# A change to a kernel

A Trainium2 kernel in raw Bass. Each change is traced through the code before it is run; then its result is given, and at the end why.

## The inputs

From the reference program:

~~~python
D_MODEL = 2048
BATCH = 1
SEQ = 256
DEPTH = 2
CHUNK = 64
N_MIXERS = 3
NORM_EPS = 1e-6
NEG = -1e30
D_FF = -(-8 * D_MODEL // (3 * 256)) * 256
CONV_WIDTH = 31
MLA_HEADS = D_MODEL // 128
Q_LORA_RANK = 512
KV_LORA_RANK = 512
QK_NOPE_DIM = 128
QK_ROPE_DIM = 64
V_HEAD_DIM = 128
MLA_ROPE_THETA = 10000.0
Q_BLOCK = 128
SWA_HEAD_DIM = 64
SWA_HEADS = D_MODEL // SWA_HEAD_DIM
SWA_KV_HEADS = SWA_HEADS // 8
WINDOW = 128
WINDOW_CHUNKS = WINDOW // CHUNK
SWA_ROPE_THETA = 150000.0
N_CONV_LAYERS = len(range(0, DEPTH, N_MIXERS))
N_MLA_LAYERS = len(range(1, DEPTH, N_MIXERS))
N_SWA_LAYERS = len(range(2, DEPTH, N_MIXERS))
kernel_name = 'hybrid_chunk_causal_conv_mla_swa_encoder'
~~~

The reference program's inputs, by name, type and shape:

~~~text
x: float32 [1, 256, 2048]
positions: int32 [1, 256]
attn_norm_g: float32 [2, 2048]
ffn_norm_g: float32 [2, 2048]
final_norm_g: float32 [2048]
conv_w_pw1: float32 [1, 2048, 4096]
conv_b_pw1: float32 [1, 4096]
conv_w_dw: float32 [1, 31, 2048]
conv_b_dw: float32 [1, 2048]
conv_ln_g: float32 [1, 2048]
conv_ln_b: float32 [1, 2048]
conv_w_pw2: float32 [1, 2048, 2048]
conv_b_pw2: float32 [1, 2048]
mla_w_dq: float32 [1, 2048, 512]
mla_q_norm_g: float32 [1, 512]
mla_w_uq: float32 [1, 512, 3072]
mla_w_dkv: float32 [1, 2048, 576]
mla_kv_norm_g: float32 [1, 512]
mla_w_ukv: float32 [1, 512, 4096]
mla_w_o: float32 [1, 2048, 2048]
swa_w_qkv: float32 [0, 2048, 2560]
swa_b_qkv: float32 [0, 2560]
swa_sinks: float32 [0, 32]
swa_w_o: float32 [0, 2048, 2048]
swa_b_o: float32 [0, 2048]
ffn_w_gate: float32 [2, 2048, 5632]
ffn_w_up: float32 [2, 2048, 5632]
ffn_w_down: float32 [2, 5632, 2048]
~~~

## The kernel

This version passes the check below. Parts that the changes do not touch are left out, as marked.

~~~python
from contextlib import ExitStack
import numpy as np
import concourse.bass as bass
from concourse import mybir
from concourse.alu_op_type import AluOpType as ALU
F32 = mybir.dt.float32
F32R = mybir.dt.float32r
I32 = mybir.dt.int32
ACT = mybir.ActivationFunctionType
AX = mybir.AxisListType
P = 128
D = 2048
S = 256
TT = S // P
KT = D // P
DFF = 5632
CH = 512
# ... lines 18 to 22 left out
TAPS = 31
HALO = TAPS - 1
CC = D // CH
CM = CH // P
HALVES = 2 * CC
# ... lines 28 to 30 left out
NOPE = 128
ROPE = 64
VD = 128
LORA = 512
LT = LORA // P
QH = NOPE + ROPE
KVH = NOPE + VD
# ... lines 38 to 40 left out
FC = DFF // CH
G_PW1 = 0
G_PW2 = G_PW1 + 2 * CC * KG
G_FFN0 = G_PW2 + CC * KG
G_DQ = G_FFN0 + 3 * FC * KG
G_DKV = G_DQ + KG
G_KR = G_DKV + KG
G_ATT = G_KR + 1
G_WO = G_ATT + 2 * PAIRS
# ... lines 50 to 55 stand in the diff
TURN_PIECES = 5
def turn_pieces():
    q = 10 ** 59 * 2 ** (TURN_BITS * TURN_PIECES) // (2 * PI_DIGITS)
# ... lines 59 to 63 left out
def encoder(nc, x, positions, attn_norm_g, ffn_norm_g, final_norm_g, conv_w_pw1, conv_b_pw1, conv_w_dw,
            conv_b_dw, conv_ln_g, conv_ln_b, conv_w_pw2, conv_b_pw2, mla_w_dq, mla_q_norm_g, mla_w_uq,
            mla_w_dkv, mla_kv_norm_g, mla_w_ukv, mla_w_o, ffn_w_gate, ffn_w_up, ffn_w_down, inv_freq, out):
    ctx = ExitStack()
    with ctx:
        def sb(name, shape, dt=F32):
            return ctx.enter_context(nc.sbuf_tensor(name, shape, dt))
        def sem(name):
            return ctx.enter_context(nc.semaphore(name))
        resid = sb("resid", [P, TT, D])
        ytmp = sb("ytmp", [P, TT, D])
# ... lines 75 to 77 left out
        x_lo = sb("x_lo", [P, KT, S], F32R)
        raw = sb("raw", [P, RING, GK * CH])
        w_hi = sb("w_hi", [P, RING, GK * CH], F32R)
        with nc.sbuf_tensor("below_diag", [P, 2, GK * CH], F32):
            with nc.sbuf_tensor("diag_last", [P, 2, PE_TAPS_LAST, P], F32) as diag_last:
                pass
        w_lo = sb("w_lo", [P, RING, GK * CH], F32R)
        a_hi = sb("a_hi", [P, 2, LT, S], F32R)
        a_lo = sb("a_lo", [P, 2, LT, S], F32R)
        row_bc = sb("row_bc", [P, D])
        scratch = sb("scratch", [P, 3584])
        ident = sb("ident", [P, P])
# ... lines 90 to 95 stand in the diff
        cosT = sb("cosT", [P, S])
        sinT = sb("sinT", [P, S])
        freq = sb("freq", [P, 1])
        stat = sb("stat", [P, 2])
        rstd = sb("rstd", [P, 2])
        newton = sb("newton", [P, 2])
        bn = sb("bn", [P, TT, HALVES, 6])
        mv = sb("mv", [P, TT, 2])
        shift = sb("shift", [P, TT])
        nmax = sb("nmax", [P, 4])
        esum = sb("esum", [P, 4])
        erec = sb("erec", [P, 4])
        ps = ctx.enter_context(nc.psum_tensor("ps", [P, 8, 512], F32))
        vec_row = scratch[0:R_ALL, 1024:1024 + P]
        bias1_row = scratch[0:2 * KT, 1024 + P:1024 + 2 * P]
        tap_row = scratch[0:4 * TAPS, 1024 + 2 * P:1024 + 6 * P].rearrange("p (q c) -> p q c", q=4)
        ang, a_top, a_low, frac, turns, whole, pos_f, pos_i = [scratch[:, S * n:S * n + S] for n in range(8)]
        vbuf = scratch[:, 0:CM * (S + HALO)].rearrange("p (m s) -> p m s", m=CM)
        o = CM * (S + HALO)
        acc = scratch[:, o:o + CM * S].rearrange("p (m s) -> p m s", m=CM)
        glu_sig = scratch[:, o + CM * S:o + 2 * CM * S].rearrange("p (m s) -> p m s", m=CM)
        z_buf, z_sig, z_act = [scratch[:, 1024 * n:1024 * n + 1024].rearrange("p (b f) -> p b f", b=2)
                               for n in range(3)]
        ff_sig = scratch[:, 0:1024].rearrange("p (t f) -> p t f", t=TT)
        ff_h = scratch[:, 1024:2048].rearrange("p (t f) -> p t f", t=TT)
        qT = scratch[:, 0:512].rearrange("p (a s) -> p a s", a=2)
# ... lines 122 to 128 stand in the diff
        mask = ytmp[:, 1, 1280:1664]
        rope_a = ytmp[:, 0, 1024:1280]
        rope_b = ytmp[:, 0, 1280:1536]
        lat_junk = ytmp[:, 0, 1024:1536]
        swap = ytmp[:, 1, 1792:1920]
        twice = ytmp[0:ROPE, 0, 1536:1664]
        swap_twice = ytmp[0:ROPE, 0, 1664:1792]
        k_raw = ytmp[0:ROPE, 0, 1792:2048]
        rstd_rows = ytmp[:, 0, 1792:2048].rearrange("p (t c) -> p t c", t=TT)
        c_q = ytmp[:, :, 0:LORA]
        c_kv = ytmp[:, :, LORA:2 * LORA]
        out_t = out[0].rearrange("(t p) d -> p t d", p=P)
        def hi32(ap):
            return ap.bitcast(F32)
# ... lines 143 to 148 stand in the diff
        hi_done = sem("hi_done")
        lo_dve = sem("lo_dve")
        group_used = sem("group_used")
        consts = sem("consts")
# ... lines 153 to 157 left out
        sq_act = sem("sq_act")
        rstd_ready = sem("rstd_ready")
        y_act = sem("y_act")
        y_dve = sem("y_dve")
# ... lines 162 to 166 left out
        glu_sig_done = sem("glu_sig_done")
        glu_done = sem("glu_done")
        conv_step = sem("conv_step")
# ... lines 170 to 175 stand in the diff
        out_added = sem("out_added")
        ff_sig_done = sem("ff_sig_done")
        ff_h_done = sem("ff_h_done")
# ... lines 179 to 181 left out
        lat_tr = sem("lat_tr")
        kr_raw_done = sem("kr_raw_done")
        kr_twice = sem("kr_twice")
# ... lines 185 to 190 stand in the diff
        qk_done = sem("qk_done")
        v_done = sem("v_done")
        scored = sem("scored")
# ... lines 194 to 204 left out
        def val(n0, i=None, per=0):
            return n0 if i is None else i * per + n0
        def wait_lo(eng, g, i=None, per=0):
            eng.wait_ge(lo_dve, val(g - G_PW2 + 1, i, per))
        def norm_counts(n):
            return KT * (n - 1)
        def small_inputs():
            def rows(v):
                return v.rearrange("(t p) -> t p", p=P)
            return [(vec_row[R_ATTN:R_ATTN + 32, :], attn_norm_g.rearrange("l (t p) -> (l t) p", p=P)),
                    (vec_row[R_FFN:R_FFN + 32, :], ffn_norm_g.rearrange("l (t p) -> (l t) p", p=P)),
# ... lines 216 to 223 stand in the diff
            def load(src, g, i=None, per=0, cols=CH, tiles=GK):
                slot = g % RING
                if g < G_PW2 + RING:
                    sp.wait_ge(group_used, g - RING + 1)
                else:
                    wait_lo(sp, g - RING, i, per)
                sp.dma_start(raw[:, slot, 0:tiles * cols].rearrange("p (k n) -> p k n", k=tiles),
                             src).then_inc(raw_in[slot], LANDED)
# ... lines 232 to 238 stand in the diff
            def pw1_loads(s):
                for j in range(KG):
                    g = G_PW1 + KG * s + j
                    slot = g % RING
                    if g >= RING:
                        sp.wait_ge(group_used, g - RING + 1)
# ... lines 245 to 257 stand in the diff
                with sp.Fori(0, CC - 1) as i:
                    for j in range(KG):
                        load(tile_rows(w, slice(GK * j, GK * j + GK), bass.ds(i * CH + CH, CH)), g0 + KG + j, i, KG)
            square_loads(conv_w_pw2[0], G_PW2)
            def ffn_loads(l, g0):
                wg, wu, wd = ffn_w_gate[l], ffn_w_up[l], ffn_w_down[l]
                def up(g, c, i=None, per=0):
                    base = 0 if i is None else i * CH
                    for n, w in ((0, wg), (1, wu)):
                        for j in range(KG):
                            load(tile_rows(w, slice(GK * j, GK * j + GK), bass.ds(base + CH * c, CH)),
# ... lines 269 to 285 left out
            def pair_loads(g, h, i=None, per=0, step=0):
                base = 0 if i is None else i * step
                slot = g % RING
                wait_lo(sp, g - RING, i, per)
                dst = raw[:, slot, 0:LT * 2 * QH].rearrange("p (k n) -> p k n", k=LT)
# ... lines 291 to 305 left out
            for t in range(TT):
                sp.wait_ge(rows_dve, t + 1)
                sp.dma_start(out_t[:, t, D // 2:], ytmp[:, t, D // 2:]).then_inc(stored, 16)
            sp.wait_ge(stored, 16 * 2 * TT)
        @block.gpsimd
        def _(pool):
            pool.memset(ident[:, :], 0.0).then_inc(consts, 1)
# ... lines 313 to 319 stand in the diff
            pool.tensor_scalar(swap2[:, :, 0:half], eye[:, :, half:ROPE], -1.0, None, ALU.mult).then_inc(swaps, 1)
            pool.tensor_copy(swap2[:, :, half:ROPE], eye[:, :, 0:half]).then_inc(swaps, 1)
            pool.wait_ge(swaps, 2)
            for n in range(2):
                pool.tensor_copy(twice[:, ROPE * n:ROPE * n + ROPE], ident[0:ROPE, 0:ROPE]).then_inc(swaps, 1)
                pool.tensor_copy(swap_twice[:, ROPE * n:ROPE * n + ROPE], swap[0:ROPE, 0:ROPE]).then_inc(swaps, 1)
# ... lines 326 to 330 left out
            for idx, (n, t) in enumerate(FINAL):
                pool.wait_ge(out_added, ADDED[5] + TT * CC * (FC - 1) + idx + 1)
                pool.tensor_tensor(ytmp[:, t, CH * n:CH * n + CH], resid[:, t, CH * n:CH * n + CH],
# ... lines 334 to 342 stand in the diff
            def hi(g, i=None, per=0):
                slot = g % RING
                act.wait_ge(raw_in[slot], val(LANDED * (g // RING + 1), i, LANDED * per // RING))
                if g >= G_PW2 + RING:
                    act.wait_ge(group_used, val(g - RING + 1, i, per))
                act.activation(w_hi[:, slot, :], raw[:, slot, :], ACT.Copy).then_inc(hi_done, 1)
# ... lines 349 to 356 stand in the diff
                    act.activation(ytmp[:, 0, CH * n:CH * n + CH], resid[:, 0, CH * n:CH * n + CH], ACT.Copy,
                                   scale=rstd[:, 0:1]).then_inc(y_act, 1)
                act.wait_ge(vec_done, 1)
                for b in range(0, KT // 2, 2):
                    act.wait_ge(x_tr, b + 1)
                    for k in (2 * b, 2 * b + 1):
                        act.activation(x_f[:, k, :], ps[:, b, S * (k % 2):S * (k % 2) + S], ACT.Copy,
                                       scale=vec_col[:, gain + k:gain + k + 1]).then_inc(xf_act, 1)
            def chunk_hi(norm, n, gain):
                for kk in range(GK):
# ... lines 367 to 369 left out
                    act.activation(x_hi[:, k, :], ps[:, TBANK[norm][n] + kk // 2, S * (kk % 2):S * (kk % 2) + S],
                                   ACT.Copy, scale=vec_col[:, gain + k:gain + k + 1]).then_inc(xhi_done, 1)
            def norm(norm, gain, done=0):
# ... lines 373 to 375 left out
                act.activation(ytmp[:, 0, :], resid[:, 0, :], ACT.Square, accum_out=stat[:, 0:1]).then_inc(sq_act, 1)
            first_norm(R_ATTN)
            act.wait_ge(vec_done, 3)
            for mm in range(2):
                for w in range(PE_TAPS_LAST):
                    act.activation(diag_last[:, mm, w, :], ident[:, :], ACT.Copy,
                                   scale=tap_col[:, w, KT - 2 + mm:KT - 1 + mm]).then_inc(diag_done, 1)
# ... lines 383 to 389 left out
                    act.activation(glu_sig[:, 2 * u + mm, :], ps[:, 2 * u + 1, S * mm:S * mm + S], ACT.Sigmoid,
                                   bias=bias1_col[:, col:col + 1]).then_inc(glu_sig_done, 1)
# ... lines 392 to 397 stand in the diff
                gate_sigmoid(s)
                if s > 0:
# ... lines 400 to 402 left out
            gate_sigmoid(HALVES - 1)
            rows_out(HALVES - 2)
            hi(G_PW2 + 2)
            hi(G_PW2 + 3)
            rows_out(HALVES - 1)
            act.wait_ge(rstd_ready, 2)
            for c in range(CC):
                act.activation(ytmp[:, 0, CH * c:CH * c + CH], ytmp[:, 0, CH * c:CH * c + CH], ACT.Identity,
                               bias=shift[:, 0:1], scale=rstd[:, 0:1]).then_inc(y_act, 1)
            def gain_and_sigmoid(b):
                act.wait_ge(x_tr, XT[1] + b + 1)
                if b >= 2:
                    act.wait_ge(z_act_done, b - 1)
                for kk in range(2):
                    k = 2 * b + kk
                    act.activation(z_buf[:, b % 2, S * kk:S * kk + S], ps[:, b, S * kk:S * kk + S], ACT.Identity,
                                   bias=vec_col[:, R_LNB + k:R_LNB + k + 1],
                                   scale=vec_col[:, R_LNG + k:R_LNG + k + 1]).then_inc(z_done, 1)
# ... lines 421 to 438 left out
            def ffn(l, g0):
                hi(g0 + 3)
                def gate_sig(used, i=None):
                    for t in range(TT):
                        act.wait_ge(group_used, val(used, i, 12))
                        act.activation(ff_sig[:, t, :], ps[:, t, :], ACT.Sigmoid,
                                       scale=rstd[:, t:t + 1]).then_inc(ff_sig_done, 1)
                def hidden(c0, i=None):
                    for b in range(2):
                        act.wait_ge(ff_tr, val(2 * (FC * l + c0) + b + 1, i, 2))
# ... lines 449 to 452 left out
                act.wait_ge(rstd_ready, RSTD[(2, 5)[l]])
# ... lines 454 to 518 left out
            def pair_exp(h, i=None):
                for a in range(2):
                    for q, (lo_, hi_) in enumerate(((0, P), (P, 3 * P))):
                        act.wait_ge(max_done, val(4 * h + 2 * a + q + 1, i, 8))
                        act.activation(prob[:, a, lo_:hi_], prob[:, a, lo_:hi_], ACT.Exp,
                                       bias=nmax[:, 2 * a + q:2 * a + q + 1],
                                       accum_out=esum[:, 2 * a + q:2 * a + q + 1]).then_inc(exp_done, 1)
# ... lines 526 to 542 left out
            for idx, (n, t) in enumerate(FINAL):
                act.wait_ge(out_added, ADDED[5] + TT * CC * (FC - 1) + idx + 1)
                act.wait_ge(sq_act, SQ[5] + idx)
                act.activation(ff_sig[:, t, :], resid[:, t, CH * n:CH * n + CH], ACT.Square,
                               accum_out=ssq[:, t, n:n + 1]).then_inc(sq_act, 1)
                if (n, t) in TILE_END:
                    act.wait_ge(scaled_g, idx + 1)
                    act.wait_ge(rstd_ready, RSTD[6] + t)
                    act.activation(ytmp[:, t, 0:D // 2], ytmp[:, t, 0:D // 2], ACT.Copy,
                                   scale=rstd[:, t:t + 1]).then_inc(rows_act, 1)
                    act.wait_ge(rows_act, t + 1)
                    act.dma_start(out_t[:, t, 0:D // 2], ytmp[:, t, 0:D // 2]).then_inc(stored, 16)
        @block.vector
        def _(dve):
            links = [0]
            def link(ins):
                links[0] += 1
                ins.then_inc(chain, 1)
                dve.wait_ge(chain, links[0])
            def lo(g, i=None, per=0):
                dve.wait_ge(hi_done, val(g - G_PW2 + 1, i, per))
                dve.tensor_tensor(w_lo[:, g % RING, :], raw[:, g % RING, :], hi32(w_hi[:, g % RING, :]),
                                  ALU.subtract).then_inc(lo_dve, 1)
            def inv_sqrt(root=rstd, c=slice(0, TT)):
                link(dve.tensor_scalar(newton[:, c].bitcast(I32), stat[:, c].bitcast(I32), 1, None, ALU.logical_shift_right))
                link(dve.tensor_scalar(root[:, c].bitcast(I32), newton[:, c].bitcast(I32), -1.0, float(0x5F3759DF),
                                       ALU.mult, ALU.add))
                for step in range(3):
                    link(dve.scalar_tensor_tensor(newton[:, c], root[:, c], -0.5, root[:, c], ALU.mult, ALU.mult))
                    link(dve.tensor_tensor(newton[:, c], newton[:, c], stat[:, c], ALU.mult))
                    last = dve.scalar_tensor_tensor(root[:, c], newton[:, c], 1.5, root[:, c], ALU.add, ALU.mult)
                    if step < 2:
                        link(last)
                return last
            def mean_square(n, width):
                dve.wait_ge(sq_act, n)
                link(dve.tensor_scalar(stat[:, :], stat[:, :], 1.0 / width, EPS, ALU.mult, ALU.add))
            def chunk_lo(norm, n, gain):
                for kk in range(GK):
# ... lines 582 to 584 left out
                    dve.scalar_tensor_tensor(x_lo[:, k, :], ps[:, TBANK[norm][n] + kk // 2, S * (kk % 2):S * (kk % 2) + S],
                                             vec_col[:, gain + k:gain + k + 1], hi32(x_hi[:, k, :]),
                                             ALU.mult, ALU.subtract).then_inc(xlo_done, 1)
            def square_sum(norm):
                link(dve.tensor_tensor_reduce(out=ytmp[:, 1, :], in0=resid[:, 1, :], in1=resid[:, 1, :], scale=1.0,
                                              scalar=0.0, op0=ALU.mult, op1=ALU.add, accum_out=stat[:, 1:2]))
# ... lines 591 to 602 stand in the diff
                                      None, ALU.mult).then_inc(y_dve, 1)
                dve.wait_ge(vec_t, 1)
                dve.tensor_copy(vec_col[:, :], ps[:, 6, 0:R_ALL]).then_inc(vec_done, 1)
# ... lines 606 to 608 left out
                for b in range(1, KT // 2, 2):
                    dve.wait_ge(x_tr, b + 1)
                    for k in (2 * b, 2 * b + 1):
                        dve.tensor_scalar(x_f[:, k, :], ps[:, b, S * (k % 2):S * (k % 2) + S],
                                          vec_col[:, gain + k:gain + k + 1], None, ALU.mult).then_inc(xf_dve, 1)
# ... lines 614 to 618 left out
            dve.wait_ge(x_in[1], 16)
            first_norm(R_ATTN)
            dve.wait_ge(bias2_in, 16)
            dve.wait_ge(y_act, CC)
            dve.wait_ge(y_dve, CC)
            for t in range(TT):
                dve.tensor_tensor(resid[:, t, :], resid[:, t, :], row_bc[:, :], ALU.add).then_inc(out_added, 1)
            dve.memset(vbuf[:, :, 0:HALO], 0.0).then_inc(conv_step, 1)
            def conv_half(s):
# ... lines 628 to 630 left out
                for mm in range(2):
                    m, tile = 2 * u + mm, 2 * s + mm
                    dve.wait_ge(glu_sig_done, tile + 1)
                    dve.scalar_tensor_tensor(vbuf[:, m, HALO:], ps[:, 2 * u, S * mm:S * mm + S],
                                             bias1_col[:, tile:tile + 1], glu_sig[:, m, :],
                                             ALU.add, ALU.mult).then_inc(glu_done, 1)
                if s >= 2:
                    dve.wait_ge(conv_tr, TT * (s - 1))
                for w in range(w0, TAPS):
                    if s == HALVES - 2 and w == TAPS - 8:
                        lo(G_PW2)
                    for mm in range(2):
                        m, tile = 2 * u + mm, 2 * s + mm
                        if w == w0:
                            dve.wait_ge(glu_done, tile + 1)
                            dve.tensor_scalar(acc[:, m, :], vbuf[:, m, w:w + S], tap_col[:, w, tile:tile + 1],
                                              vec_col[:, R_BDW + tile:R_BDW + tile + 1],
                                              ALU.mult, ALU.add).then_inc(conv_step, 1)
                            continue
                        dve.wait_ge(conv_step, 1 + DVE_STEPS * s + 2 * (w - w0) + mm - 1)
                        dve.scalar_tensor_tensor(acc[:, m, :], vbuf[:, m, w:w + S], tap_col[:, w, tile:tile + 1],
                                                 acc[:, m, :], ALU.mult, ALU.add).then_inc(conv_step, 1)
                if s > 0:
# ... lines 654 to 665 stand in the diff
            link(inv_sqrt())
            dve.scalar_tensor_tensor(shift[:, :], mv[:, :, 0], -1.0, rstd[:, :], ALU.mult, ALU.mult).then_inc(rstd_ready, 1)
            for c in range(CC):
                dve.tensor_scalar(ytmp[:, 1, CH * c:CH * c + CH], ytmp[:, 1, CH * c:CH * c + CH], mv[:, 1, 0:1],
                                  rstd[:, 1:2], ALU.subtract, ALU.mult).then_inc(y_dve, 1)
            def silu(b):
                dve.wait_ge(z_sig_done, b + 1)
                if b >= 2:
                    dve.wait_ge(xlo_done, norm_counts(1) + 2 * b - 2)
                dve.tensor_tensor(z_act[:, b % 2, :], z_buf[:, b % 2, :], z_sig[:, b % 2, :],
                                  ALU.mult).then_inc(z_act_done, 1)
# ... lines 677 to 683 left out
                                  ALU.subtract).then_inc(xlo_done, 2)
                if b % 2 == 0 and b // 2 < KG - 1:
                    lo(G_PW2 + b // 2 + 1)
# ... lines 687 to 692 stand in the diff
                link(dve.tensor_tensor(a_low, ang, a_top, ALU.subtract))
                link(dve.memset(turns, 0.0))
            def rope_turns(n):
                piece = turn_pieces()[TURN_PIECES - 1 - n]
                for part in (a_low, a_top):
                    link(dve.tensor_scalar(whole.bitcast(I32), part, piece, None, ALU.mult))
                    link(dve.scalar_tensor_tensor(frac, part, piece, whole.bitcast(I32), ALU.mult, ALU.subtract))
                    link(dve.tensor_tensor(turns, turns, frac, ALU.add))
            def rope_reduced(quarter, dst, n):
                magic = 1.5 * 2.0 ** 23
                link(dve.tensor_scalar(frac, turns, quarter, None, ALU.add))
# ... lines 704 to 706 left out
                dve.tensor_scalar(dst[:, :], frac, 3.1415925, -3.1415925, ALU.min, ALU.max).then_inc(turn_ready, 1)
                dve.wait_ge(turn_ready, n)
            def add_block(g0, n):
                for t in range(TT):
                    dve.wait_ge(group_used, g0 + KG * n + KG)
                    cols = slice(CH * n, CH * n + CH)
                    dve.tensor_tensor(resid[:, t, cols], resid[:, t, cols], ps[:, TT * n + t, :],
                                      ALU.add).then_inc(out_added, 1)
# ... lines 715 to 737 left out
            def square(g0):
                def add(i=None):
                    for t in range(TT):
                        dve.wait_ge(group_used, val(g0 + KG if i is None else g0 + 2 * KG, i, KG))
                        if i is None:
                            cols, src = slice(0, CH), ps[:, t, :]
                        else:
                            cols = bass.ds(i * CH + CH, CH)
                            src = ps[:, bass.ds(i * TT + TT + t, 1), :].rearrange("p b n -> p (b n)")
# ... lines 747 to 830 left out
            def latent(which, bank):
                dst = c_q if which == 0 else c_kv
# ... lines 833 to 859 left out
            dve.tensor_tensor(k_raw, ps[0:ROPE, 4, 0:S], rope_b[0:ROPE, :], ALU.mult).then_inc(kr_raw_done, 1)
# ... lines 861 to 867 left out
            dve.tensor_tensor(krT, rope_a, rope_b, ALU.add).then_inc(kr_done, 1)
            def pair_raw(g, h, i=None):
                dve.wait_ge(group_used, val(g + 1, i, 4))
                dve.tensor_copy(q_raw, ps[:, 1, 0:S]).then_inc(q_raw_done, 1)
                dve.wait_ge(q_raw_done, val(3 * h + 1, i, 6))
                dve.tensor_tensor(rope_a, q_raw, cosT[:, :], ALU.mult).then_inc(q_raw_done, 1)
# ... lines 874 to 878 left out
            def pair_out(h, i=None):
                for a in range(2):
                    dve.wait_ge(xhi_done, val(norm_counts(4) + 2 * h + a + 1, i, 4))
                    dst, high = (x_lo[:, 2 * h + a, :], x_hi[:, 2 * h + a, :]) if i is None else \
                        (x_lo[:, bass.ds(i * 4 + 2 * h + a, 1), :].rearrange("p k s -> p (k s)"),
                         x_hi[:, bass.ds(i * 4 + 2 * h + a, 1), :].rearrange("p k s -> p (k s)"))
                    dve.tensor_tensor(dst, ps[:, 6 + a, 0:S], hi32(high), ALU.subtract).then_inc(xlo_done, 1)
            def pair_keys(g, h, i=None):
                dve.wait_ge(group_used, val(g + 2, i, 4))
                dve.tensor_copy(v_sb.rearrange("p t f -> p (t f)"), ps[:, 3, :]).then_inc(v_done, 1)
            def pair_queries(h, i=None):
# ... lines 890 to 896 stand in the diff
                    dve.scalar_tensor_tensor(prob[:, a, :], ps[:, 4 + a, 0:3 * P], SM_SCALE, mask,
                                             ALU.mult, ALU.add).then_inc(prob_done, 1)
                    for q, (lo_, hi_) in enumerate(((0, P), (P, 3 * P))):
                        dve.wait_ge(prob_done, val(7 * h + a + 1, i, 14))
                        dve.tensor_reduce(nmax[:, 2 * a + q:2 * a + q + 1], prob[:, a, lo_:hi_], AX.X, ALU.max,
                                          negate=True).then_inc(max_done, 1)
                dve.wait_ge(exp_done, val(4 * h + 4, i, 8))
                dve.reciprocal(erec[:, :], esum[:, :]).then_inc(prob_done, 1)
                dve.wait_ge(prob_done, val(7 * h + 3, i, 14))
                for a in range(2):
                    for q, (lo_, hi_) in enumerate(((0, P), (P, 3 * P))):
                        dve.tensor_scalar(prob[:, a, lo_:hi_], prob[:, a, lo_:hi_], erec[:, 2 * a + q:2 * a + q + 1],
                                          None, ALU.mult).then_inc(prob_done, 1)
# ... lines 910 to 934 left out
        def _(pe):
            def w_rows(tensor, slot, cols=CH):
                return tensor[:, slot, 0:(GK * CH // cols) * cols].rearrange("p (k n) -> p k n", n=cols)
            def product(dst, pairs, first, last, skip=False):
                for n, (lhsT, rhs) in enumerate(pairs):
                    ins = pe.matmul(dst, lhsT, rhs, start=first and n == 0, stop=last and n == len(pairs) - 1,
# ... lines 941 to 944 left out
            def token_group(g, i, per, j, dst, xh, xl, kt0, n_groups, x_count=None):
# ... lines 946 to 948 left out
                for kk in range(GK):
                    if x_count is not None and kk % 2 == 0:
                        pe.wait_ge(xlo_done, x_count + kt0 + kk + 2)
                    for t in range(TT):
                        k = kt0 + kk
                        ins = product(dst[t],
                                      three(xh[:, k, P * t:P * t + P], xl[:, k, P * t:P * t + P], wh[:, kk, :], wl[:, kk, :]),
                                      j == 0 and kk == 0, j == n_groups - 1 and kk == GK - 1)
                ins.then_inc(group_used, 1)
            def transposes(n, y_count):
                for b in range(KT // 2):
# ... lines 960 to 964 left out
                    for kk in range(2):
                        for t in range(TT):
                            ins = pe.transpose(ps[:, b, S * kk + P * t:S * kk + P * t + P],
                                               ytmp[:, t, P * (2 * b + kk):P * (2 * b + kk) + P], ident[:, :])
                    ins.then_inc(x_tr, 1)
            def residual_transposes(norm, n, added):
                pe.wait_ge(out_added, added + TT * (n + 1))
                for b in range(2):
                    for kk in range(2):
                        for t in range(TT):
                            k = GK * n + 2 * b + kk
# ... lines 976 to 982 stand in the diff
            for q in range(4):
                ins = pe.transpose(ps[:, 7, 4 * TAPS * q:4 * TAPS * q + 4 * TAPS], tap_row[:, q, :],
                                   ident[0:4 * TAPS, 0:4 * TAPS])
            ins.then_inc(vec_t, 1)
            transposes(0, 0)
            def channel_half(s):
                u = s % 2
                for j in range(KG):
# ... lines 991 to 1000 left out
                    for kk in range(GK):
                        k = GK * j + kk
                        for m in range(CM):
                            ins = product(ps[:, 2 * u + m // 2, S * (m % 2):S * (m % 2) + S],
                                          [(w[:, kk, P * m:P * m + P], x_f[:, k, :])],
                                          k == 0 and m % 2 == 0, k == KT - 1, skip=True)
                    ins.then_inc(group_used, 1)
            def conv_rows(s):
                u = s % 2
                pe.wait_ge(conv_step, 1 + DVE_STEPS * (s + 1))
                for t in range(TT):
                    for mm in range(2):
                        ins = pe.transpose(ps[:, 4 + 2 * u + t, P * mm:P * mm + P], acc[:, 2 * u + mm, P * t:P * t + P],
                                           ident[:, :])
                    ins.then_inc(conv_tr, 1)
            def conv_rows_last():
# ... lines 1017 to 1026 left out
                for t in range(TT):
                    for mm in range(2):
                        ins = product(ps[:, 6 + t, P * mm:P * mm + P],
# ... lines 1030 to 1037 left out
            def square(g0, x_count, between=None):
# ... lines 1039 to 1043 left out
                with pe.Fori(0, CC - 1) as i:
                    dst = [ps[:, bass.ds(i * TT + TT + t, 1), :].rearrange("p b n -> p (b n)") for t in range(TT)]
# ... lines 1046 to 1148 left out
            for k in range(KT):
                ins = product(ps[0:ROPE, 4, 0:S], [(wh[:, k, :], x_hi[:, k, :]), (wh[:, k, :], x_lo[:, k, :]),
# ... lines 1151 to 1155 left out
            def pair_project(g, h, i=None):
# ... lines 1157 to 1160 left out
                for a in range(2):
                    for k in range(LT):
                        cols = slice(NOPE * a, NOPE * a + NOPE)
# ... lines 1164 to 1166 left out
                for k in range(LT):
                    cols = slice(2 * NOPE, 2 * QH)
                    ins = product(ps[:, 1, 0:S], [(wh[:, k, cols], a_hi[:, 0, k, :]), (wh[:, k, cols], a_lo[:, 0, k, :]),
# ... lines 1170 to 1180 left out
                for a in range(2):
                    for k in range(LT):
                        cols = slice(KVH * a, KVH * a + NOPE)
# ... lines 1184 to 1186 left out
                if not (h == 0 and i is None):
                    pe.wait_ge(v_done, val(h, i, 2))
                for t in range(TT):
                    for k in range(LT):
                        def values(w):
                            return w[:, k, :].rearrange("p (a n) -> p a n", a=2)[:, :, NOPE:KVH]
                        toks = slice(P * t, P * t + P)
                        ins = product(ps[:, 3, S * t:S * t + S].rearrange("p (a n) -> p a n", a=2),
                                      three(a_hi[:, 1, k, toks], a_lo[:, 1, k, toks], values(wh), values(wl)),
                                      k == 0, k == LT - 1)
                ins.then_inc(group_used, 1)
            def pair_out(h, i=None):
                pe.wait_ge(prob_done, val(7 * h + 7, i, 14))
                for a in range(2):
                    if not (h == 0 and i is None):
                        base = norm_counts(4) + 2 * h - 2 + a + 1
                        pe.wait_ge(xlo_done, val(base, i, 4))
                    for s in range(3):
                        ins = pe.transpose(ps[:, 6 + a, P * s:P * s + P], prob[:, a, KEYS[s]], ident[:, :])
                    ins.then_inc(prob_tr, 1)
                for a in range(2):
                    pe.wait_ge(pT_done, val(2 * h + a + 1, i, 4))
                    pe.matmul(ps[:, 6 + a, 0:S], v_sb[:, 0, VD * a:VD * a + VD], pT[:, a, 0:S], start=True, stop=False)
                    pe.matmul(ps[:, 6 + a, P:S], v_sb[:, 1, VD * a:VD * a + VD], pT[:, a, S:S + P], start=False,
                              stop=True).then_inc(pv_done, 1)
            def pair_queries(h, i=None):
                pe.wait_ge(q_raw_done, val(3 * h + 1, i, 6))
# ... lines 1214 to 1229 stand in the diff
            pair_queries(0)
            pair_scores(0)
            with pe.Fori(0, (PAIRS - 2) // 2) as i:
# ... lines 1233 to 1242 left out
            chunks_to_ffn(5, ADDED[3])
            ffn(1, G_FFN1, norm_counts(5), ADDED[5])
ADDED = {2: TT + TT * CC, 3: TT + TT * CC * (1 + FC), 5: TT + TT * CC * (2 + FC), 6: TT + TT * CC * (2 + 2 * FC)}
# ... lines 1246 to 1252 stand in the diff
_INS = ['x', 'positions', 'attn_norm_g', 'ffn_norm_g', 'final_norm_g', 'conv_w_pw1', 'conv_b_pw1', 'conv_w_dw',
        'conv_b_dw', 'conv_ln_g', 'conv_ln_b', 'conv_w_pw2', 'conv_b_pw2', 'mla_w_dq', 'mla_q_norm_g', 'mla_w_uq',
        'mla_w_dkv', 'mla_kv_norm_g', 'mla_w_ukv', 'mla_w_o', 'ffn_w_gate', 'ffn_w_up', 'ffn_w_down']
def kernel(**inputs):
# ... lines 1257 to 1261 left out
    power = np.arange(0, ROPE, 2, dtype=np.float32) / np.float32(ROPE)
    freqs = np.float32(1) / (10000.0 ** power.astype(np.float64)).astype(np.float32)
    named.append(("inv_freq", np.tile(freqs, P // len(freqs)).reshape(P, 1)))
# ... lines 1265 to 1271 left out
~~~

## The check

Each version is built for the chip and then run in the instruction-level simulator with its race detector on. The run must end, and the outputs must be finite and agree with the reference within bounds. A version can fail by a data race, a semaphore race, a deadlock, NaN or inf, wrong values, a read of memory that it has not written, or a refusal by the build. The simulator fills memory that was never written with NaN and refuses most reads of bytes that still belong to an earlier tile.

## Change 1, to the kernel above

~~~diff
--- before.py
+++ after.py
@@ -50,6 +50,7 @@
 G_FFN1 = G_WO + CC * KG
 R_ATTN, R_FFN, R_LNG, R_LNB, R_BDW, R_QN, R_KVN = 0, 32, 64, 80, 96, 112, 116
 R_ALL = 120
+SMALL = 9
 PI_DIGITS = 314159265358979323846264338327950288419716939937510582097494
 TWO_PI = 2 * PI_DIGITS / 10 ** 59
 TURN_BITS = 12
@@ -90,6 +91,7 @@
         tap_col = sb("tap_col", [P, TAPS, KT])
         vec_col = sb("vec_col", [P, R_ALL])
         bias1_col = sb("bias1_col", [P, 2 * KT])
+        qr_pad = sb("qr_pad", [P, 2, S])
         rlat = sb("rlat", [P, 2])
         rcomb = sb("rcomb", [P, 2])
         ssq = sb("ssq", [P, TT, CC])
@@ -122,7 +124,6 @@
         kT = scratch[:, 512:1024].rearrange("p (a s) -> p a s", a=2)
         v_sb = scratch[:, 1024:1536].rearrange("p (t f) -> p t f", t=TT)
         q_raw = scratch[:, 1536:1792]
-        qrT = scratch[:, 1792:2048]
         prob = scratch[:, 2048:2816].rearrange("p (a f) -> p a f", a=2)
         pT = scratch[:, 2816:3584].rearrange("p (a f) -> p a f", a=2)
         krT = ytmp[:, 1, 1024:1280]
@@ -143,6 +144,7 @@
         x_in = [sem(f"x_in{t}") for t in range(TT)]
         warm = sem("warm")
         small_in = sem("small_in")
+        freq_in = sem("freq_in")
         bias2_in = sem("bias2_in")
         final_g_in = sem("final_g_in")
         raw_in = [sem(f"raw_in{n}") for n in range(RING)]
@@ -170,6 +172,7 @@
         diag_done = sem("diag_done")
         row_done = sem("row_done")
         conv_tr = sem("conv_tr")
+        last_stats = sem("last_stats")
         z_done = sem("z_done")
         z_sig_done = sem("z_sig_done")
         z_act_done = sem("z_act_done")
@@ -185,6 +188,7 @@
         kr_done = sem("kr_done")
         pos_in = sem("pos_in")
         swaps = sem("swaps")
+        qr_zero = sem("qr_zero")
         q_raw_done = sem("q_raw_done")
         qr_swapped = sem("qr_swapped")
         qr_done = sem("qr_done")
@@ -216,8 +220,7 @@
                     (vec_row[R_LNG:R_LNG + KT, :], rows(conv_ln_g[0])), (vec_row[R_LNB:R_LNB + KT, :], rows(conv_ln_b[0])),
                     (vec_row[R_BDW:R_BDW + KT, :], rows(conv_b_dw[0])), (vec_row[R_QN:R_QN + LT, :], rows(mla_q_norm_g[0])),
                     (vec_row[R_KVN:R_KVN + LT, :], rows(mla_kv_norm_g[0])), (bias1_row, rows(conv_b_pw1[0])),
-                    (tap_row, conv_w_dw[0].rearrange("w (t p) -> (w t) p", p=P).rearrange("(q r) p -> r q p", q=4)),
-                    (freq[:, :], inv_freq)]
+                    (tap_row, conv_w_dw[0].rearrange("w (t p) -> (w t) p", p=P).rearrange("(q r) p -> r q p", q=4))]
         block = ctx.enter_context(nc.Block())
         @block.sync
         def _(sp):
@@ -232,7 +235,6 @@
             def tile_rows(w, rows, cols):
                 return w.rearrange("(k p) n -> p k n", p=P)[:, rows, cols]
             x_t = x[0].rearrange("(t p) d -> p t d", p=P)
-            small = small_inputs()
             for t in range(TT):
                 sp.dma_start(resid[:, t, :], x_t[:, t, :]).then_inc(x_in[t], 16)
             w1 = conv_w_pw1[0].rearrange("(k p) (h n) -> p k h n", p=P, h=2)
@@ -245,13 +247,13 @@
                     dst = raw[:, slot, :].rearrange("p (k h n) -> p k h n", k=GK, h=2)
                     for h in range(2):
                         if s == 0 and j == 1 and h == 0:
-                            for n in range(len(small) // 2):
-                                sp.dma_start(*small[n]).then_inc(small_in, 16)
-                            sp.wait_ge(small_in, 16 * 10)
+                            sp.wait_ge(small_in, 16 * SMALL)
                         sp.dma_start(dst[:, :, h, :], w1[:, GK * j:GK * j + GK, h, CH // 2 * s:CH // 2 * (s + 1)]
                                      ).then_inc(raw_in[slot], LANDED // 2)
             for s in range(HALVES):
                 pw1_loads(s)
+                if s == 1:
+                    sp.dma_start(freq[:, :], inv_freq).then_inc(freq_in, 16)
             def square_loads(w, g0):
                 for j in range(KG):
                     load(tile_rows(w, slice(GK * j, GK * j + GK), slice(0, CH)), g0 + j)
@@ -313,7 +315,11 @@
             pool.wait_ge(consts, 1)
             pool.affine_select(out=ident[:, :], in_=ident[:, :], compare_op=ALU.not_equal, fill=1.0, base=0,
                                pattern=[[-1, P]], channel_multiplier=1).then_inc(consts, 1)
+            pool.wait_ge(consts, 2)
+            for a in range(2):
+                pool.memset(qr_pad[ROPE * (1 - a):ROPE * (2 - a), a, :], 0.0).then_inc(qr_zero, 1)
             pool.wait_ge(rstd_ready, RSTD[3])
+            pool.wait_ge(qr_zero, 2)
             half = ROPE // 2
             eye = ident[:, :].rearrange("p (h r) -> p h r", h=2)
             swap2 = swap.rearrange("p (h r) -> p h r", h=2)
@@ -334,9 +340,8 @@
                                    row_bc[:, CH * n:CH * n + CH], ALU.mult).then_inc(scaled_g, 1)
         @block.scalar
         def _(act):
-            small = small_inputs()
-            for n in range(len(small) // 2, len(small)):
-                act.dma_start(*small[n]).then_inc(small_in, 16)
+            for dst, src in small_inputs():
+                act.dma_start(dst, src).then_inc(small_in, 16)
             act.wait_ge(consts, 2)
             act.activation(esum[:, 0:1], ident[:, 0:1], ACT.Square).then_inc(warm, 1)
             act.wait_ge(warm, 1)
@@ -349,8 +354,6 @@
             def first_norm(gain):
                 act.wait_ge(x_in[0], 16)
                 act.activation(ytmp[:, 0, :], resid[:, 0, :], ACT.Square, accum_out=stat[:, 0:1]).then_inc(sq_act, 1)
-                act.wait_ge(x_in[1], 16)
-                act.activation(ytmp[:, 1, D // 2:], resid[:, 1, D // 2:], ACT.Square, accum_out=ssq[:, 1, 0:1]).then_inc(sq_act, 1)
                 act.dma_start(row_bc[:, :], conv_b_pw2[0:1, :].to_broadcast([P, D])).then_inc(bias2_in, 16)
                 act.wait_ge(rstd_ready, 1)
                 for n in range(CC):
@@ -392,6 +395,8 @@
             def rows_out(s):
                 for t in range(TT):
                     act.wait_ge(conv_tr, TT * s + t + 1)
+                    if s == HALVES - 1:
+                        act.wait_ge(last_stats, t + 1)
                     act.activation(ytmp[:, t, CH // 2 * s:CH // 2 * (s + 1)], ps[:, 4 + 2 * (s % 2) + t, 0:CH // 2],
                                    ACT.Copy).then_inc(row_done, 1)
             for s in range(HALVES - 1):
@@ -591,12 +596,7 @@
                 mean_square(SQ[norm], D)
                 inv_sqrt().then_inc(rstd_ready, 1)
             def first_norm(gain):
-                link(dve.tensor_tensor_reduce(out=ytmp[:, 1, 0:D // 2], in0=resid[:, 1, 0:D // 2], in1=resid[:, 1, 0:D // 2],
-                                              scale=1.0, scalar=0.0, op0=ALU.mult, op1=ALU.add, accum_out=stat[:, 1:2]))
-                dve.wait_ge(sq_act, SQ[0])
-                link(dve.tensor_tensor(stat[:, 1:2], stat[:, 1:2], ssq[:, 1, 0:1], ALU.add))
-                mean_square(SQ[0], D)
-                inv_sqrt().then_inc(rstd_ready, 1)
+                square_sum(0)
                 dve.wait_ge(rstd_ready, RSTD[0])
                 for n in range(CC):
                     dve.tensor_scalar(ytmp[:, 1, CH * n:CH * n + CH], resid[:, 1, CH * n:CH * n + CH], rstd[:, 1:2],
@@ -654,12 +654,19 @@
                     row_stats(s - 1)
             def row_stats(s):
                 for t in range(TT):
-                    dve.wait_ge(row_done, TT * s + t + 1)
-                    last = dve.bn_stats(bn[:, t, s, :], ytmp[:, t, CH // 2 * s:CH // 2 * (s + 1)])
-                return last
+                    if s < HALVES - 1:
+                        dve.wait_ge(row_done, TT * s + t + 1)
+                        src = ytmp[:, t, CH // 2 * s:CH // 2 * (s + 1)]
+                    else:
+                        dve.wait_ge(conv_tr, TT * s + t + 1)
+                        src = ps[:, 4 + 2 * (s % 2) + t, 0:CH // 2]
+                    last = dve.bn_stats(bn[:, t, s, :], src)
+                    if s == HALVES - 1:
+                        last.then_inc(last_stats, 1)
             for s in range(HALVES):
                 conv_half(s)
-            link(row_stats(HALVES - 1))
+            row_stats(HALVES - 1)
+            dve.wait_ge(last_stats, TT)
             for t in range(TT):
                 link(dve.bn_aggr(mv[:, t, :], bn[:, t, :, :].rearrange("p c s -> p (c s)")))
             link(dve.tensor_scalar(stat[:, :], mv[:, :, 1], EPS, None, ALU.add))
@@ -687,6 +694,7 @@
             def rope_angle():
                 dve.wait_ge(xlo_done, norm_counts(1) + KT)
                 dve.wait_ge(pos_in, 16)
+                dve.wait_ge(freq_in, 16)
                 link(dve.tensor_copy(pos_f, pos_i.bitcast(I32)))
                 link(dve.tensor_scalar(ang, pos_f, freq[:, 0:1], None, ALU.mult))
                 link(dve.tensor_scalar(a_top.bitcast(I32), ang.bitcast(I32), -4096, None, ALU.bitwise_and))
@@ -890,7 +898,9 @@
                 dve.wait_ge(qr_swapped, val(h + 1, i, 2))
                 dve.tensor_tensor(rope_b, ps[:, 1, S:2 * S], sinT[:, :], ALU.mult).then_inc(q_raw_done, 1)
                 dve.wait_ge(q_raw_done, val(3 * h + 3, i, 6))
-                dve.tensor_tensor(qrT, rope_a, rope_b, ALU.add).then_inc(qr_done, 1)
+                for a in range(2):
+                    r = slice(ROPE * a, ROPE * a + ROPE)
+                    dve.tensor_tensor(qr_pad[r, a, :], rope_a[r, :], rope_b[r, :], ALU.add).then_inc(qr_done, 1)
             def pair_softmax(h, i=None):
                 for a in range(2):
                     dve.wait_ge(scored, val(2 * h + a + 1, i, 4))
@@ -976,7 +986,7 @@
                             ins = pe.transpose(ps[:, TBANK[norm][n] + b, S * kk + P * t:S * kk + P * t + P],
                                                resid[:, t, P * k:P * k + P], ident[:, :])
                     ins.then_inc(x_tr, 1)
-            pe.wait_ge(small_in, 16 * 10)
+            pe.wait_ge(small_in, 16 * SMALL)
             pe.wait_ge(consts, 2)
             pe.transpose(ps[:, 6, 0:R_ALL], vec_row, ident[0:R_ALL, 0:R_ALL])
             pe.transpose(ps[:, 6, P:P + 2 * KT], bias1_row, ident[0:2 * KT, 0:2 * KT])
@@ -1214,16 +1224,16 @@
                 pe.matmul(ps[:, 1, S:2 * S], swap, q_raw, start=True, stop=True).then_inc(qr_swapped, 1)
             def pair_scores(h, i=None):
                 pe.wait_ge(qk_done, val(2 * h + 2, i, 4))
-                pe.wait_ge(qr_done, val(h + 1, i, 2))
                 if h == 0 and i is None:
                     pe.wait_ge(kr_done, 1)
+                    pe.wait_ge(qr_zero, 2)
                 for a in range(2):
-                    r = slice(ROPE * a, ROPE * a + ROPE)
+                    pe.wait_ge(qr_done, val(2 * h + a + 1, i, 4))
                     for q, cols in enumerate((slice(0, P), slice(P, 3 * P))):
                         toks = slice(P * q, P * q + P)
                         keys = P * (q + 1)
                         pe.matmul(ps[:, 4 + a, cols], qT[:, a, toks], kT[:, a, 0:keys], start=True, stop=False)
-                        ins = pe.matmul(ps[:, 4 + a, cols], qrT[r, toks], krT[r, 0:keys], start=False, stop=True)
+                        ins = pe.matmul(ps[:, 4 + a, cols], qr_pad[:, a, toks], krT[:, 0:keys], start=False, stop=True)
                     ins.then_inc(scored, 1)
             KEYS = (slice(0, P), slice(P, 2 * P), slice(2 * P, 3 * P))
             pair_project(G_ATT, 0)
@@ -1246,7 +1256,7 @@
 XT = {0: 0, 1: KT // 2, 2: KT, 3: 3 * KT // 2, 5: 2 * KT}
 TBANK = {0: (0, 2, 4, 6), 2: (0, 2, 4, 6), 3: (2, 0, 2, 4), 5: (0, 2, 4, 6)}
 RSTD = {0: 1, 2: 3, 3: 4, 5: 7, 6: 8}
-SQ = {0: 2, 2: 3, 3: 4, 5: 7}
+SQ = {0: 1, 2: 2, 3: 3, 5: 6}
 AHI = {0: 0, 1: 2 * FC + 2 * LT}
 TILE_END = ((CC - 1, 0), (CC - 1, 1))
 FINAL = [(0, 0), (0, 1), (1, 0), (1, 1), (2, 0), (3, 0), (2, 1), (3, 1)]
~~~

### Trace

1. Diff hunks in order.
- `SMALL = 9`: a constant for the `small_in` waits.
- `qr_pad` [P, 2, S] F32: 2048 bytes per partition; the view `qrT` goes.
- Semaphores `freq_in`, `last_stats`, `qr_zero`.
- `small_inputs()` loses `(freq[:, :], inv_freq)`.
- SP no longer issues small loads; it waits for `16 * SMALL`, and loads `freq` after s == 1.
- Pool zeroes two quarters of `qr_pad`.
- ACT issues all small loads.
- ACT `first_norm` loses a Square on `resid[:, 1, D // 2:]`, with its `x_in[1]` wait and one `sq_act` increment.
- ACT `rows_out(7)` also waits for `last_stats`.
- DVE `first_norm` uses `square_sum(0)`.
- DVE `row_stats(7)` reads PSUM banks 6 and 7 in place of `ytmp`, and waits for `conv_tr` in place of `row_done`.
- `rope_angle` waits for `freq_in`.
- `pair_queries` writes `qr_pad` in two halves; `qr_done` counts 2 per pair.
- PE waits for `16 * SMALL`; `pair_scores` uses 128 rows of `qr_pad` and `krT`.
- `SQ` shifts down by one.

2. Small loads. The list holds attn, ffn, ln_g, ln_b, b_dw, q_norm, kv_norm, bias1 and tap: 9 entries, so `small_in` reaches 144 = `16 * SMALL`. ACT issues all nine before any wait, so SP's wait cannot close a cycle. The waits ask for the full total, so no partial count is trusted.

3. `freq`. SP issues `sp.dma_start(freq[:, :], inv_freq).then_inc(freq_in, 16)` once. The printed reader is `tensor_scalar(ang, pos_f, freq[:, 0:1], ...)`, behind `dve.wait_ge(freq_in, 16)`. The semaphore has one DMA, so 16 means landed.

4. First norm. Can DVE read `resid[:, 1, :]` early? `dve.wait_ge(x_in[1], 16)` stands before the call. `square_sum(0)` links the reduction, then `mean_square(SQ[0], D)` waits for `sq_act` >= 1, which is ACT's Square of tile 0 into `stat[:, 0:1]`. One `rstd_ready` increment follows, as `RSTD[0]` = 1 needs. ACT's remaining printed work in this function reads `resid[:, 0]` only, so losing ACT's `x_in[1]` wait exposes nothing there. `SQ` 1, 2, 3, 6 is the old table less the one removed increment. The latent code's use of the count is left out.

5. Space. `KG` and `RING` are left out; with `GK` = 4 and `RING` = 4 (the loops step counts by `per // RING` with per 4 and 12), a ring tensor is 32768 bytes. Four tensors `resid`, `ytmp`, `x_hi`, `x_lo` at 16384 give 65536; three rings 98304; `a_hi`, `a_lo`, `row_bc` 24576; `scratch` 14336; `ident` 512: 203264. `tap_col`, `vec_col`, `bias1_col` add 2592; `qr_pad` 2048; `cosT` and `sinT` 2048; the rest about 540. The sum is near 210500, against about 208 KiB (the Trainium skill's "SBUF" page), provided `x_f` is a view, which left-out lines decide. Nothing printed shows an overflow.

6. `qr_pad` zeroing. Pool, a = 0: partitions 64 to 127 of plane 0; a = 1: partitions 0 to 63 of plane 1. DVE, a = 0: partitions 0 to 63 of plane 0; a = 1: partitions 64 to 127 of plane 1. The four quarters are disjoint and cover both planes. PE waits for `qr_zero` >= 2 at the first `pair_scores`, and both values are needed for 2. DVE's two inputs and output all start at partition r.start (0 or 64), so the quadrants agree.

7. Score counts. h = 0: PE waits 1, then 2. h = 1 with i = 0: 3, 4; a middle trip i = 1 gives 7, 8, per 4. DVE increments two per pair in the same order, so each count is met by exactly the matching add. Could the upper half of `krT` be unwritten? `dve.tensor_tensor(krT, rope_a, rope_b, ALU.add)` writes all 128 partitions, and the old a = 1 matmul already read rows 64 to 127. Zero times finite adds nothing. For overwriting `qr_pad` at the next pair, DVE first waits `qr_swapped`; the exact loop order is left out, but that hazard has the form `qrT` had.

8. Last statistics, PSUM side. s = 7: DVE waits `conv_tr` 15 and 16, and reads banks 6 and 7. ACT's `rows_out(7)` waits for the same counts and for `last_stats` 1 and 2, so ACT reads bank 6 only after DVE has finished it, and bank 7 likewise. While ACT reads bank 6, DVE reads bank 7: no collision. VectorE may read PSUM. `dve.wait_ge(last_stats, TT)` precedes `bn_aggr`, so `bn` is complete as well.

9. Last statistics, SBUF side. The removed `dve.wait_ge(row_done, TT * s + t + 1)` for s = 7 asked for 15 and 16. What else rested on it? `rows_out(7)` still writes `ytmp[:, t, 1792:2048]` on ACT, incrementing `row_done` to 15 and 16. The next DVE instructions include:
- `bn_aggr`, chain links;
- `inv_sqrt`, chain links;
- `shift`, with `rstd_ready`;
- `dve.tensor_scalar(ytmp[:, 1, CH * c:CH * c + CH], ytmp[:, 1, CH * c:CH * c + CH], mv[:, 1, 0:1], ...)`.

With c = 3 the last covers columns 1536 to 2047 of tile 1. Columns 1536 to 1791 came from s = 6, covered by `row_done` 14 in `row_stats(6)`. Columns 1792 to 2047 come from ACT's t = 1 copy.

10. Is there any other edge from that ACT copy to the DVE read? DVE's waits after `row_stats(7)` are `last_stats`, which DVE itself increments, and `chain`, also its own. The hunk ends on `link(dve.tensor_scalar(stat...EPS...))` and the printed text continues with `link(inv_sqrt())`, so no line is hidden between. The edge runs only the other way: `last_stats` >= 2 lets ACT start the copy. ACT then does `rows_out(7)` and waits `rstd_ready`, but tells DVE nothing that DVE awaits. So ACT's write of `ytmp[:, 1, 1792:2048]` and DVE's read and rewrite of the same bytes are unordered. The "Trainium Architecture" page says engines run in parallel and synchronise only through semaphores.

11. Would values go wrong? The roughly eighteen linked DVE instructions after `last_stats` make ACT likely to finish first, so the numbers probably survive. The race does not depend on that: the detector looks for an ordering, and there is none on any schedule.

12. Tile 0: ACT's c = 3 Identity reads what ACT's own `rows_out` wrote, and `rstd_ready` >= 2 no longer implies `row_done` 15. This is a same-engine matter.

13. Weighing. Loads, counts, zero padding and PSUM banks close. The removed `row_done` wait leaves DVE's normalisation of `ytmp[:, 1, 1536:2048]` unordered with ACT's last row copy. Forecast: the race detector stops the run with a data race on `ytmp`.

Verdict before the run: it fails with a data race (chance of passing: 5 in 100).

### Result

The version failed with a data race.

~~~text
RaceCondition: Single-core race (core 0)
READ(ytmp) without proper synchronization with prior op WRITE(ytmp) which is Activation instruction #88, but this READ is only synchronized with Activation instructions through #84.
Prior Instruction I-771 : ACT Activation wait:S[last_stats]>=2 out=[dt.float32@ytmp_set+3840:[[4096, 128], [1, 256]]] in=[dt.float32@ps_set+3584:[[4096, 128], [1, 256]], 0, 1, 0] func=ActivationFunctionType.Copy  update:S[row_done]++1
Current Instruction I-2646 : DVE TensorScalarPtr out=[dt.float32@ytmp_set+3584:[[4096, 128], [1, 512]]] in=[dt.float32@ytmp_set+3584:[[4096, 128], [1, 512]], dt.float32@mv_set+2:[[4, 128], [1, 1]], dt.float32@rstd_set+1:[[2, 128], [1, 1]]] op0=AluOpType.subtract reverse0=False op1=AluOpType.mult reverse1=False apply_transpose=False is_tensor_scalar_addr=False is_scalar_tensor_tensor=False is_tensor_tensor_scan=False negate_second_output=False  update:S[y_dve]++1
~~~

## Trying a fix

Steps 9 and 10 found this: Activation #88 (I-771) writes offset 3840, and DVE I-2646 reads 3584 to 4095, synchronised only through #84. DVE must wait for `row_done` 16 before `shift` increments `rstd_ready`; there the wait also covers ACT's tile 0 read in step 12.

~~~diff
--- before.py
+++ after.py
@@ -672,4 +672,5 @@
             link(dve.tensor_scalar(stat[:, :], mv[:, :, 1], EPS, None, ALU.add))
             link(inv_sqrt())
+            dve.wait_ge(row_done, TT * HALVES)
             dve.scalar_tensor_tensor(shift[:, :], mv[:, :, 0], -1.0, rstd[:, :], ALU.mult, ALU.mult).then_inc(rstd_ready, 1)
             for c in range(CC):
~~~

`TT * HALVES` is 16, the count after both last row copies, so `shift` and every later DVE read follow them; ACT's `rstd_ready` >= 2 then implies them too. No cycle arises: the copies need only `last_stats` 2 from DVE, given earlier, and ACT reaches them before waiting for `rstd_ready`. What remains is a second fault hidden behind the first, in the left-out `sq_act` counts or the order around `qr_pad`. That risk is modest. Chance of passing: 88 in 100.

The patched version passed the check.

The run confirms that with the patch the check finds no race and the values agree; the patched version was not run on a chip. The patch cures the fault. It gives up the overlap of `shift` and tile 1's columns 0 to 1535 with ACT's last copies. A DVE wait at c = 3 alone would keep it, but would leave tile 0's read to an ACT wait. No run tested the tile 0 effect alone.

## Why change 1 failed

The rule comes from the code and the message, and the Trainium skill's architecture page agrees: engines run in parallel and only semaphores order them. In the original kernel the `row_done` waits for 15 and 16 in `row_stats(HALVES - 1)` stood before DVE's `tensor_scalar` on `ytmp[:, 1, CH * c:CH * c + CH]` and, through `rstd_ready`, before ACT's `Identity` on tile 0.

On hardware the values could go wrong. ACT runs `hi(G_PW2 + 2)` and `hi(G_PW2 + 3)`, which wait for DMAs, before `rows_out(HALVES - 1)`, so it can be late.

The trace in hindsight. Steps 9 and 10 decided it, naming the exact write, read and missing wait.

Step 11 is false in "roughly eighteen linked DVE instructions": 14 are linked (2 `bn_aggr`, 1 EPS, 11 in `inv_sqrt`); `shift` and three `tensor_scalar`s, unlinked, make 18 in all. Its guess that ACT is "likely to finish first" left out the two `hi` calls ahead of the copy.

Step 12's tile 0 doubt is real in form: `rstd_ready` no longer stands behind `row_done` 15. The patched version closes it, since DVE waits for `row_done` 16 before `shift` increments `rstd_ready`; the message does not name it.

Step 5 inferred `GK` and `RING`, and assumed that `x_f` is a view, because the lines that define them are left out; the version built, which settles that the space suffices. The passing run clears the other doubts in the simulator only.

To carry over. When a reader is moved from an SBUF copy to its PSUM source, list every later access to the copied bytes, on that engine and on any engine that is ordered through its signals: the removed wait may have been the only edge ordering those too.
